# A change to a kernel

A Trainium2 kernel in Tile. Each change is traced through the code before it is run; then its result is given, and at the end why.

## The inputs

From the reference program:

~~~python
D_MODEL = 1024
BATCH = 1
SEQ = 512
DEPTH = 2
GRID_W = 64
CTX_LEN = 256
HEAD_DIM = 64
ROPE_BASE = 10000.0
EPS = 1e-6
NEG_INF = -1e30
Q_BLOCK = 128
MLA_HEADS = 8
MLA_NOPE = 64
MLA_ROPE = 32
MLA_V = 64
MLA_Q_RANK = 256
MLA_KV_RANK = 128
MLA_IN = MLA_Q_RANK + MLA_KV_RANK + MLA_ROPE
NA_HEADS = 8
NA_KR_MAX = 8
NA_KC = 16
NA_CB = 16
NA_KB = 2 * NA_KC
SWA_HEADS = 16
SWA_KV_HEADS = 2
SWA_WINDOW = 128
SWA_BLOCK = 128
D_FF = (-(-8 * D_MODEL // 3) + 255) // 256 * 256
EVEN_IN = MLA_IN + 3 * NA_HEADS * HEAD_DIM
EVEN_OUT = MLA_HEADS * MLA_V + NA_HEADS * HEAD_DIM
ODD_IN = (SWA_HEADS + 2 * SWA_KV_HEADS) * HEAD_DIM
ODD_OUT = SWA_HEADS * HEAD_DIM
N_EVEN = (DEPTH + 1) // 2
N_ODD = DEPTH // 2
kernel_name = 'hybrid_mla_natten_swa_dit'
_drawn_inputs = setup_inputs
def setup_inputs(seed: int = 0) -> dict:
    key = jax.random.key(seed)
    ks = jax.random.split(key, 20)
    nrm = jax.random.normal
    f32 = jnp.float32
    return {
        'x': nrm(ks[0], (BATCH, SEQ, D_MODEL), f32),
        'c': nrm(ks[1], (BATCH, D_MODEL), f32),
        'ctx': nrm(ks[2], (BATCH, CTX_LEN, D_MODEL), f32),
        'c_ctx': nrm(ks[3], (D_MODEL,), f32),
        'mod_w': nrm(ks[4], (DEPTH, D_MODEL, 6 * D_MODEL), f32) * (0.5 * D_MODEL ** -0.5),
        'mod_b': nrm(ks[5], (DEPTH, 6 * D_MODEL), f32) * 0.02,
        'even_w_in': nrm(ks[6], (N_EVEN, D_MODEL, EVEN_IN), f32) * D_MODEL ** -0.5,
        'mla_q_norm': 1.0 + 0.02 * nrm(ks[7], (N_EVEN, MLA_Q_RANK), f32),
        'mla_kv_norm': 1.0 + 0.02 * nrm(ks[8], (N_EVEN, MLA_KV_RANK), f32),
        'mla_w_q_up': nrm(ks[9], (N_EVEN, MLA_Q_RANK, MLA_HEADS * (MLA_NOPE + MLA_ROPE)), f32) * MLA_Q_RANK ** -0.5,
        'mla_w_uk': nrm(ks[10], (N_EVEN, MLA_HEADS, MLA_KV_RANK, MLA_NOPE), f32) * MLA_NOPE ** -0.5,
        'mla_w_uv': nrm(ks[11], (N_EVEN, MLA_HEADS, MLA_KV_RANK, MLA_V), f32) * MLA_KV_RANK ** -0.5,
        'na_rel_bias': 0.2 * nrm(ks[12], (N_EVEN, NA_HEADS, 2 * NA_KR_MAX - 1, 2 * NA_KC - 1), f32),
        'even_w_out': nrm(ks[13], (N_EVEN, EVEN_OUT, D_MODEL), f32) * EVEN_OUT ** -0.5,
        'odd_w_in': nrm(ks[14], (N_ODD, D_MODEL, ODD_IN), f32) * D_MODEL ** -0.5,
        'swa_sinks': nrm(ks[15], (N_ODD, SWA_HEADS), f32),
        'odd_w_out': nrm(ks[16], (N_ODD, ODD_OUT, D_MODEL), f32) * ODD_OUT ** -0.5,
        'ffn_w_gate_up': nrm(ks[17], (DEPTH, D_MODEL, 2 * D_FF), f32) * D_MODEL ** -0.5,
        'ffn_w_down': nrm(ks[18], (DEPTH, D_FF, D_MODEL), f32) * D_FF ** -0.5,
        'final_norm': 1.0 + 0.02 * nrm(ks[19], (D_MODEL,), f32),
    }
def setup_inputs(seed=0):
    import zlib
    import numpy as np
    out = dict(_drawn_inputs(seed))
    spreads = {}
    factors = {'mla_q_norm': 8.0,
     'mla_kv_norm': 8.0,
     'na_rel_bias': 8.0,
     'swa_sinks': 28.791,
     'final_norm': 8.108}
    for name, (base, spread) in spreads.items():
        noise = np.random.default_rng([zlib.crc32(name.encode()), seed]).standard_normal(out[name].shape)
        drawn = base * np.exp(spread * noise) if base else spread * noise
        out[name] = jnp.asarray(drawn.astype(out[name].dtype))
    for name, factor in factors.items():
        out[name] = (out[name] * factor).astype(out[name].dtype)
    return out
~~~

## The kernel

This version passes the check below.

~~~python
from collections import deque
from contextlib import ExitStack, contextmanager
import numpy as np
import concourse.bass as bass
from concourse import mybir
from concourse._compat import with_exitstack
F32 = mybir.dt.float32
F32R = mybir.dt.float32r
AF = mybir.ActivationFunctionType
ALU = mybir.AluOpType
AX = mybir.AxisListType
P = 128
D = 1024
KT = D // P
NL = 512
NX = 256
NT = NL + NX
GW = 64
CB = 16
NBLK = 4
EPS = 1e-6
BIG = -1e30
NFF = 22
CHUNKS = ((0, 6), (6, 6), (12, 5), (17, 5))
MLA_SCALE = 96.0 ** -0.5
LOWEST = -3.0e38
LATS = slice(0, NL)
CTXS = slice(NL, NT)
BUFS = dict(b=24, part=4, st=12, wr=3, wh=3, wl=3, p=8, ph=4, pl=4, sm=10, nb=2)
PBUFS = dict(s=3, t=2, o=1, d=2)
LAG = 1
EV = "ldr"
WHEN = 1
QF = 1
NR = "nb"
LATER = 300
PE_MODS = ((0, 1), (0, 4))
SCALES = (1, 1, 1, 1, 0, 0, 0, 0)
KEEP = 1
OUTQ = 1
E0, E1, EF = 1, 1, 0
ORDER = ("q", "q01", "q2k", "nm")
COPY = ("vva", "vva", "vva")
L3 = 50
SCHED = dict(schedule_with_timeline_sim=True)
TURN = ("t", "ttd", "ttd")
LOWER = 50
HB = 0
HF = 0
LOE = {(0, 2, 0): None, (0, 2, 1): 1, (0, 5, 0): None, (0, 5, 1): 1, (1, 2, 0): None, (1, 2, 1): None, (1, 5, 0): None, (1, 5, 1): None}
PATTERN = ("fbsfbsfbsfs",) * 3
BG = ((1, 2, 1, 1, 0), 4, (2, 0), (0, 0))
STEPS = ((6, 10, 8, 10), 3, 4)
HALVES = (slice(0, 256), slice(256, 512))
SWAP8 = [(i // 16) * 16 + (i % 16 + 8) % 16 for i in range(32)]
SWAP16 = [(i + 16) % 32 for i in range(32)]
def span(n):
    return max(0, n - 1), min(NBLK, n + 2)
@with_exitstack
def hybrid_kernel(ctx: ExitStack, tc, I, out):
    nc = tc.nc
    sb = ctx.enter_context(tc.tile_pool(name="sb", bufs=1))
    ps = ctx.enter_context(tc.tile_pool(name="ps", bufs=1, space=bass.MemoryType.PSUM))
    dr = ctx.enter_context(tc.tile_pool(name="dr", bufs=1, space=bass.MemoryType.DRAM))
    count = [0]
    def T(tag, shape, dt=F32):
        count[0] += 1
        return sb.tile(shape, dt, tag=tag, name=f"{tag}_{count[0]}", bufs=BUFS.get(tag, 1))
    def B(dt=F32, tag="b"):
        return T(tag, [P, NT], dt)
    def PS(tag):
        count[0] += 1
        return ps.tile([P, 512], F32, tag=tag, name=f"ps{tag}_{count[0]}", bufs=PBUFS[tag])
    ring = [0]
    def PG():
        ring[0] += 1
        return PS("stsdtsd"[ring[0] % 7])
    def dma(o, i):
        return nc.sync.dma_start(f(o), f(i))
    V, S, G, PE = nc.vector, nc.scalar, nc.gpsimd, nc.tensor
    def f(ap):
        return ap.bitcast(F32) if ap.dtype == F32R else ap
    def const(name, shape, dt=F32):
        t = T(name if dt is F32 else "nb", shape, F32)
        dma(t, I[name])
        if dt is F32:
            return t
        r = T(name + "_r", shape, dt)
        S.copy(r, t)
        return r
    cond_col, pick = T("cond_col", [P, KT, 32]), T("pick", [P, 2])
    dma(cond_col, I["cond_col"])
    dma(pick, I["pick"])
    cond = T("cond", [P, 2, D])
    X = [B() for _ in range(KT)]
    for k in range(KT):
        dma(X[k][:, LATS], I["xc"][k, :, LATS])
    modb = const("modb", [P, 96])
    ident_r = const("ident", [P, P], F32R)
    def load_cond():
        for v in range(2):
            dma(cond[:, v, :], I["cond"][v].partition_broadcast(P))
            S.activation(cond[:, v, :], cond[:, v, :], AF.Silu)
    ident = f(ident_r)
    eps = T("eps", [P, 1])
    V.memset(eps, EPS)
    ones = T("ones", [P, P])
    V.memset(ones, 1.0)
    zeros = T("zeros", [P, 1])
    G.memset(zeros, 0.0)
    S.activation(cond_col, cond_col, AF.Silu)
    MOD = {}
    dense = [True]
    def mods_pe(l, comp, get):
        one = float(comp in (1, 4))
        for v in range(2):
            MOD[l, comp, v] = T(f"mod{l}{comp}{v}", [P, 8])
        for c in range(4):
            o = get()
            for k in range(KT):
                if k % 2 == 0:
                    w = T("st", [P, 512]) if comp == 1 else T(("ph", "pl")[k // 2 % 2], [P, 512])
                    dma(w, I["mod_wp"][PE_MODS.index((l, comp)), c, k // 2])
                g = slice(32 * (k % 4), 32 * (k % 4) + 32)
                PE.matmul(o[g, :NX], cond_col[:, k], w[:, NX * (k % 2) : NX * (k % 2) + NX], start=k < 4, stop=k > 3)
            t, d = T("p", [P, NX]), get()
            S.copy(t, o[:, :NX])
            for m in range(2):
                PE.matmul(d[:, 2 * m : 2 * m + 2], t[:, m * P : (m + 1) * P], pick, start=True, stop=True)
            for v in range(2):
                r = MOD[l, comp, v][:, 2 * c : 2 * c + 2]
                at = l * 48 + comp * 8 + 2 * c
                V.scalar_tensor_tensor(r, d[:, :4].rearrange("p (m x) -> p m x", x=2)[:, :, v], one,
                                       modb[:, at : at + 2], op0=ALU.add, op1=ALU.add)
                for m in range(2):
                    MOD[l, comp, v, 2 * c + m] = r[:, m : m + 1]
            yield
    def mod_tile(l, comp, m, vecs):
        at, ts, one = l * 48 + comp * 8 + m, {}, float(comp in (1, 4))
        for v in vecs:
            if m == 0:
                MOD[l, comp, v] = T(f"mod{l}{comp}{v}", [P, 8])
            ts[v] = MOD[l, comp, v][:, m : m + 1]
        if dense[0]:
            rs, ws = [], []
            for i in range(2):
                w, c = T(("ph", "pl")[i], [P, 512]), slice(512 * i, 512 * i + 512)
                dma(w, I["mod_w"][at, :, c])
                if 0 in vecs:
                    junk = T("p", [P, 512], mybir.dt.bfloat16)
                    V.tensor_tensor_reduce(out=junk, in0=w, in1=cond[:, 0, c], op0=ALU.mult, op1=ALU.add, scale=1.0,
                                           scalar=ts[0] if i else 0.0, accum_out=ts[0])
                ws.append(w)
            if 0 in vecs:
                V.scalar_tensor_tensor(ts[0], ts[0], one, modb[:, at : at + 1], op0=ALU.add, op1=ALU.add)
                MOD[l, comp, 0, m] = ts[0]
                yield
            if 1 in vecs:
                for i, w in enumerate(ws):
                    rs.append(T("part", [P, 1]))
                    G.tensor_tensor(w, w, cond[:, 1, 512 * i : 512 * i + 512], op=ALU.mult)
                    S.activation(w, w, AF.Identity, accum_out=rs[i])
                V.tensor_tensor(ts[1], rs[0], rs[1], op=ALU.add)
                V.scalar_tensor_tensor(ts[1], ts[1], one, modb[:, at : at + 1], op0=ALU.add, op1=ALU.add)
                MOD[l, comp, 1, m] = ts[1]
                yield
            return
        w = T("wr", [P, D])
        dma(w, I["mod_w"][at])
        for v, t in ts.items():
            junk = T("pl", [P, D], mybir.dt.bfloat16)
            V.tensor_tensor_reduce(out=junk, in0=w, in1=cond[:, v, :], op0=ALU.mult, op1=ALU.add, scale=1.0, scalar=0.0,
                                   accum_out=t)
            V.scalar_tensor_tensor(t, t, one, modb[:, at : at + 1], op0=ALU.add, op1=ALU.add)
            MOD[l, comp, v, m] = t
            yield
    def component(l, comp):
        if (l, comp) in PE_MODS:
            yield from mods_pe(l, comp, PG if dense[0] else PQ)
            return
        for m in range(KT):
            yield from mod_tile(l, comp, m, (0, 1))
    def all_mods():
        for comp in (2, 4, 3, 5):
            yield from component(0, comp)
        for comp in (1, 0):
            yield from component(1, comp)
        for comp in (2, 4, 3, 5):
            for m in range(KT):
                yield from mod_tile(1, comp, m, (0,))
    mods = all_mods()
    def bg(n=1):
        for _ in range(n):
            next(mods, None)
    def mod(*which):
        while which not in MOD:
            bg()
        return MOD[which]
    def load_w(src, kt, m, eng=None, tag=None):
        r = T("wr", [P, kt * m])
        dma(r, src)
        h, lo = (B(F32R, tag)[:, : kt * m] if tag else T(x, [P, kt * m], F32R) for x in ("wh", "wl"))
        S.copy(h, r)
        (G if eng else V).tensor_tensor(lo, r, f(h), op=ALU.subtract)
        return tuple(x.rearrange("p (k m) -> p k m", k=kt) for x in (h, lo))
    def mm3(outs, w, mov, first=True, last=True):
        wh, wl = w
        n = len(mov)
        for o, c in outs:
            for k, (mh, ml) in enumerate(mov):
                PE.matmul(o, wh[:, k], mh[:, c], start=first and k == 0, stop=False)
                PE.matmul(o, wh[:, k], ml[:, c], start=False, stop=False)
                PE.matmul(o, wl[:, k], mh[:, c], start=False, stop=last and k == n - 1)
    def banks(cols, get, rows=P):
        return [(get()[:rows, : c.stop - c.start], c) for c in cols]
    def PQ():
        return PS("d")
    outs = [0, None]
    def PO():
        if PBUFS["o"] > 1:
            return PS("o")[:, :NX]
        outs[0] += 1
        return outs[1][:, HALVES[outs[0] % 2]]
    def split(src, eng=None, dst=None):
        p, n = src.shape
        h, lo = dst or (B(F32R), B(F32R))
        S.copy(h[:p, :n], src)
        (eng or V).tensor_tensor(lo[:p, :n], src, f(h[:p, :n]), op=ALU.subtract)
        return h, lo
    def square_sum(acc, src, c, tag="p", eng=None):
        n = c.stop - c.start
        t = B(tag=tag)
        S.activation(t[:, :n], src[:, c], AF.Square)
        if acc is None:
            return t
        (eng or V).tensor_tensor(acc[:, :n], acc[:, :n], t[:, :n], op=ALU.add)
        return acc
    def rstd(acc, nfeat, c, r, get=PQ, tag="p"):
        n = c.stop - c.start
        m, d = n // P, get()
        col, diag = T("sm", [P, 6, 2]), B(tag=tag)
        col = col.rearrange("p a b -> p (a b)")[:, :m]
        for i in range(m):
            PE.matmul(d[:, i : i + 1], acc[:, i * P : (i + 1) * P], ones[:, :1], start=True, stop=True)
        S.activation(col, d[:, :m], AF.Sqrt, bias=eps, scale=1.0 / nfeat)
        V.reciprocal(col, col)
        V.tensor_tensor(diag[:, :n].rearrange("p (a b) -> p a b", b=P), ident.unsqueeze(1).to_broadcast([P, m, P]),
                        col.unsqueeze(2).to_broadcast([P, m, P]), op=ALU.mult)
        for i in range(0, n, 512):
            w = min(512, n - i)
            d = get()
            PE.matmul(d[:, :w], ones, diag[:, i : i + w], start=True, stop=True)
            S.copy(r[:, c.start + i : c.start + i + w], d[:, :w])
    def rms(srcs, c, r, get=PQ, tag="p"):
        acc = None
        for s in srcs:
            acc = square_sum(acc, s, c, tag)
        rstd(acc, P * len(srcs), c, r, get, tag)
    def modulate(dst, src, k, r, l, comp, v, c, eng=None):
        t = B(tag="p")
        h, lo = dst
        sc, sh = mod(l, comp + 1, v, k), mod(l, comp, v, k)
        V.scalar_tensor_tensor(t[:, c], src[:, c], sc, r[:, c], op0=ALU.mult, op1=ALU.mult)
        S.activation(h[:, c], t[:, c], AF.Identity, bias=sh, scale=1.0)
        V.scalar_tensor_tensor(lo[:, c], t[:, c], sh, f(h[:, c]), op0=ALU.add, op1=ALU.subtract)
    class Norm:
        def __init__(self, src, use, eng=None):
            self.src, self.use, self.eng, self.acc, self.r = src, use, eng, None, None
        def add(self, k, c):
            self.acc = square_sum(self.acc if k else None, self.src[k], c, eng=self.eng)
        def rest(self, acc, c, v):
            self.r = self.r or B(tag=NR)
            rstd(acc, D, c, self.r, PG)
            yield
            for k in range(KT):
                self.use(k, self.r, c, v)
                yield
    def modulated(src, l, comp, eng=None):
        res = []
        def use(k, r, c, v):
            if k == len(res):
                res.append((B(F32R), B(F32R)))
            modulate(res[k], src[k], k, r, l, comp, v, c, eng)
        return Norm(src, use, eng), res
    def rope(dst, src, tabs, swap, scale=1.0, tag="b", eng=None):
        p = src.shape[0]
        x, y = B(tag=tag), B(tag=tag)
        S.activation(x[:p, LATS], src, AF.Copy, scale=scale)
        V.stream_shuffle(y[:p, LATS], x[:p, LATS], mask=swap)
        eng = eng or G
        eng.tensor_tensor(x[:p, LATS], x[:p, LATS], tabs[:p, 0, :], op=ALU.mult)
        eng.tensor_tensor(y[:p, LATS], y[:p, LATS], tabs[:p, 1, :], op=ALU.mult)
        eng.tensor_tensor(dst, x[:p, LATS], y[:p, LATS], op=ALU.add)
    def finish_pair(po, dn, nq):
        rc, hl = T("sm", [P, 6, 2]), T("sm", [P, 6, 4], F32R)
        h, lo = (hl.rearrange("p q (s x) -> p q s x", x=2)[:, :nq, :, x] for x in range(2))
        V.reciprocal(rc[:, :nq], dn[:, :nq])
        V.tensor_copy(h, rc[:, :nq])
        V.tensor_tensor(lo, rc[:, :nq], f(h), op=ALU.subtract)
        for q0, n in ((0, 4), (4, 2))[: 1 if nq == 4 else 2]:
            c = slice(q0 * P, (q0 + n) * P)
            d = PS("t")
            for i in range(n):
                PE.matmul(d[:4, i * P : (i + 1) * P], hl[:, q0 + i, :], ident_r, start=True, stop=True)
            rows = T("pl", [P, 512], F32R)
            S.copy(rows[:4, : n * P], d[:4, : n * P])
            d = PS("t")
            PE.matmul(d[:, : n * P], sel, rows[:4, : n * P], start=True, stop=True)
            V.tensor_tensor(po[:, c], po[:, c], d[:, : n * P], op=ALU.mult)
    turns, phase = [0], [0]
    def copy(dst, src):
        turns[1:] = [turns[1] + 1] if turns[1:] else [1]
        if COPY[phase[0]][turns[1] % len(COPY[phase[0]])] == "v":
            V.tensor_copy(dst, src)
        else:
            S.copy(dst, src)
    def turned(blocks):
        n = len(blocks) * P
        turns[0] += 1
        o = PS(TURN[phase[0]][turns[0] % len(TURN[phase[0]])])
        for i, b in enumerate(blocks):
            PE.transpose(o[:, i * P : (i + 1) * P], b, ident)
        t = T(("ph", "pl")[turns[0] % 2], [P, 512])
        copy(t[:, :n], o[:, :n])
        return t
    def units_of(blocks, qtiles):
        units, cur = [], []
        for kt in sorted({kt for _, kt in blocks}, key=lambda kt: (kt < 4, kt)):
            qs = [q for q in qtiles if (q, kt) in blocks]
            if len(cur) + len(qs) > 4:
                units.append(cur)
                cur = []
            cur += [(kt, q) for q in qs]
        return units + [cur]
    def weighted(o, lanes):
        us = [units_of(blocks, qs) for _, blocks, qs in lanes]
        for n in range(len(us[0])):
            parts = [turned([blocks[q, kt] for kt, q in us[i][n]]) for i, (_, blocks, _) in enumerate(lanes)]
            at = 0
            while at < len(us[0][n]):
                for i, (v, _, qs) in enumerate(lanes):
                    kt, q = us[i][n][at]
                    w = sum(1 for x in us[i][n] if x[0] == kt)
                    r = slice(64 * i, 64 * i + 64)
                    c = slice((q - qs[0]) * P, (q - qs[0] + w) * P)
                    first, last = (n, at) == (0, 0), n == len(us[i]) - 1 and at + w == len(us[i][n])
                    PE.matmul(o[r, c], v(kt), parts[i][:, at * P : (at + w) * P], start=first, stop=last)
                at += w
            yield
    def exps(p, c, nm, dn):
        S.activation(p[:, c], p[:, c], AF.Exp, bias=nm, scale=-1.0, accum_out=dn)
    def take(p, c, s, bias, start, nm):
        V.tensor_tensor_reduce(out=p[:, c], in0=s, in1=bias, op0=ALU.add, op1=ALU.min, scale=-1.0, scalar=start,
                               accum_out=nm)
    class Head:
        def __init__(self, side, scores, v, reach, bias, start, sums, mins):
            self.side, self.scores, self.v, self.reach, self.bias, self.start = side, scores, v, reach, bias, start
            self.dn = lambda q: sums[:, q, side : side + 1]
            self.mx = lambda q: mins[:, q, side : side + 1]
    def latent_lane(h, qs, blocks):
        sc = PS("s")
        for i, n in enumerate(qs):
            h.scores(sc[:, i * NX : (i + 1) * NX], n, CTXS)
        for i, n in enumerate(qs):
            a, z = h.reach(n)
            w = (z - a) * P
            s = PS("s")[:, :w]
            h.scores(s, n, slice(a * P, z * P))
            p = B(tag="p")
            take(p, slice(w, w + NX), sc[:, i * NX : (i + 1) * NX], zeros.to_broadcast([P, NX]), h.start, h.mx(n))
            take(p, slice(0, w), s, h.bias(n), h.mx(n), h.mx(n))
            exps(p, slice(0, w + NX), h.mx(n), h.dn(n))
            for j, kt in enumerate([*range(a, z), 4, 5]):
                blocks[n, kt] = p[:, j * P : (j + 1) * P]
            yield True
    def context_lane(h, qs, blocks):
        sc, p = PS("s"), B(tag="p")
        for i, n in enumerate(qs):
            c = slice(i * NX, (i + 1) * NX)
            h.scores(sc[:, c], n, CTXS)
            take(p, c, sc[:, c], zeros.to_broadcast([P, NX]), -LOWEST, h.mx(n))
            exps(p, c, h.mx(n), h.dn(n))
            for j in range(2):
                blocks[n, 4 + j] = p[:, i * NX + j * P : i * NX + (j + 1) * P]
        yield True
    def job(lanes, use, then=None):
        all_blocks = [{} for _ in lanes]
        for (h, qs), blocks in zip(lanes, all_blocks):
            yield from (latent_lane if qs[0] < 4 else context_lane)(h, qs, blocks)
        yield False
        o = PO()
        yield from weighted(o, [(h.v, blocks, qs) for (h, qs), blocks in zip(lanes, all_blocks)])
        use(o)
        if then:
            beside(then)
    def pair_jobs(hs, po, ctx_q, then):
        for qs in (((4, 5),) if ctx_q else ()) + ((0, 1), (2, 3)):
            c = slice(qs[0] * P, qs[0] * P + NX)
            yield job([(h, qs) for h in hs], lambda o, c=c: S.copy(po[:, c], o), then if qs[0] == 2 else None)
    def head_jobs(h, po, then):
        r = slice(64 * h.side, 64 * h.side + 64)
        for qs in ((4,), (5,)), ((0, 1), (2, 3)):
            def use(o, qs=qs):
                for i, x in enumerate(qs):
                    c = slice(x[0] * P, (x[-1] + 1) * P)
                    S.copy(po[r, c], o[64 * i : 64 * i + 64, : c.stop - c.start])
            yield job([(h, x) for x in qs], use, then if qs[0][0] == 0 else None)
    @contextmanager
    def shifted(by):
        tc.cur_priority += by
        yield
        tc.cur_priority -= by
    side_work, lower = deque(), [LOWER]
    def step(n=1):
        for _ in range(n):
            while side_work:
                try:
                    with shifted(lower[0]):
                        next(side_work[0])
                    break
                except StopIteration:
                    side_work.popleft()
    def drain(gen=None):
        while side_work and (gen is None or gen in side_work):
            step()
    rate, len_jobs = [(0, 0)], [1]
    def attend(jobs, lag=LAG):
        todo = deque()
        outs[1] = PS("o") if PBUFS["o"] == 1 else None
        for j in jobs:
            n, units = rate[0]
            bg(int(len_jobs[0] * units) - int((len_jobs[0] - 1) * units))
            len_jobs[0] += 1
            pattern = PATTERN[phase[0]]
            sides, back, front = pattern.count("s"), todo.popleft() if len(todo) >= lag else None, True
            i = 0
            for x in pattern:
                if x == "s":
                    step((i + 1) * n // sides - i * n // sides)
                    i += 1
                elif x == "f":
                    front = front and next(j)
                elif back:
                    back = None if next(back, back) is back else back
            while front:
                front = next(j)
            if back:
                for _ in back:
                    pass
            todo.append(j)
        for j in todo:
            for _ in j:
                pass
    def new_q():
        return [T("st", [P, NT], F32R) for _ in range(2)]
    def new_k():
        return [(T("st", [P, NT], F32R), T("st", [P, NT], F32R)) for _ in range(2)]
    def put_q(ts, scale):
        def use(src, c):
            for side, t in enumerate(ts):
                r, x = slice(64 * side, 64 * side + 64), slice(64 - 64 * side, 128 - 64 * side)
                if scale is None:
                    S.copy(t[r, c], src[r])
                    G.tensor_tensor(t[x, c], src[r], f(t[r, c]), op=ALU.subtract)
                    continue
                S.activation(t[r, c], src[r], AF.Copy, scale=scale)
                V.scalar_tensor_tensor(t[x, c], src[r], scale, f(t[r, c]), op0=ALU.mult, op1=ALU.subtract)
        return use
    def put_k(ks):
        def use(src, c):
            for side, (k1, k2) in enumerate(ks):
                r, x = slice(64 * side, 64 * side + 64), slice(64 - 64 * side, 128 - 64 * side)
                S.copy(k1[r, c], src[r])
                S.copy(k1[x, c], src[r])
                V.tensor_tensor(k2[r, c], src[r], f(k1[r, c]), op=ALU.subtract)
                V.tensor_tensor(k2[x, c], src[r], f(k1[r, c]), op=ALU.subtract)
        return use
    def put(t, rows=P, scale=1.0):
        def use(src, c):
            S.activation(t[:rows, c], src, AF.Copy, scale=scale)
        return use
    def stacked_scores(t1, ks):
        def scores(o, q, keys):
            x = t1[:, q * P : (q + 1) * P]
            PE.matmul(o, x, ks[0][:, keys], start=True, stop=False)
            PE.matmul(o, x, ks[1][:, keys], start=False, stop=True)
        return scores
    r = B(tag="nb")
    rms(X, LATS, r, lambda: PS("t"))
    A = [(B(F32R), B(F32R)) for _ in range(KT)]
    def load_start(k):
        w = T("wr", [P, 768])
        dma(w, I["w_start"][k])
        return split(w, dst=(T("wh", [P, 768], F32R), T("wl", [P, 768], F32R)))
    def three(o, a, b, first, last):
        PE.matmul(o, a[0], b[0], start=first, stop=False)
        PE.matmul(o, a[0], b[1], start=False, stop=False)
        PE.matmul(o, a[1], b[0], start=False, stop=last)
    def start_products(k, c, ov, oqk):
        w = load_start(k)
        wv = [x[:, :512] for x in w]
        for i, o in enumerate(ov):
            tok = slice(c.start + i * P, c.start + (i + 1) * P)
            three(o, [x[:, tok] for x in A[k]], wv, k == 0, k == KT - 1)
        for i, o in enumerate(oqk):
            three(o, [x[:, 512 + i * P : 640 + i * P] for x in w], [x[:, c] for x in A[k]], k == 0, k == KT - 1)
    def project(src, use, cols=(LATS, CTXS), m=P, every=2, eng=None, w=None, get=PQ):
        w = w or load_w(src, KT, m, eng)
        for c in cols:
            o, _ = banks([c], get, m)[0]
            for k in range(KT):
                mm3([(o, c)], (w[0][:, k : k + 1], w[1][:, k : k + 1]), A[k : k + 1], k == 0, k == KT - 1)
                if k % every == every - 1:
                    yield
            use(o, c)
    def put_vs(vs, kt, o):
        for p in range(4):
            copy(vs[p][:, kt * P : (kt + 1) * P], o[:, p * P : (p + 1) * P])
    def keys_of(v, side):
        return lambda kt: v[:, kt * P + 64 * side : kt * P + 64 * side + 64]
    ov = [PS("s"), PS("s"), PS("s"), PS("t")]
    oqk = [PS("d"), PS("d")]
    turn = [0]
    def PM():
        turn[0] += 1
        return PS("ot"[turn[0] % 2])
    scales = mods_pe(0, 1, PM)
    for k in range(KT):
        for _ in range(SCALES[k]):
            next(scales)
        if k == 0:
            load_cond()
        shift = mod_tile(0, 0, k, (0, 1))
        next(shift)
        modulate(A[k], X[k], k, r, 0, 0, 0, LATS)
        if WHEN == 0:
            next(shift)
        if WHEN == 3 and k:
            next(last)
        last = shift
        start_products(k, LATS, ov, oqk)
        if WHEN == 1:
            next(shift)
    if WHEN == 3:
        next(last)
    sel = const("sel", [4, P], F32R)
    VN = [B() for _ in range(4)]
    sets = [(new_q(), new_k()) for _ in range(2)]
    put_q(sets[0][0], 0.125)(oqk[0], LATS)
    put_k(sets[0][1])(oqk[1], LATS)
    for t in range(4):
        put_vs(VN, t, ov[t])
    first = [project(I["w_in0"][1], put_q(sets[1][0], 0.125)), project(I["w_in0"][5], put_k(sets[1][1]))]
    for g in first:
        for _ in range(4):
            next(g)
    tc.cur_priority += LATER
    for k in range(KT):
        dma(X[k][:, CTXS], I["xc"][k, :, CTXS])
    rms(X, CTXS, r, lambda: PS("t"))
    for k in range(KT):
        modulate(A[k], X[k], k, r, 0, 0, 1, CTXS)
    tc.cur_priority -= LATER
    ov = [PS("s"), PS("s")]
    oqk = [PS("s")[:, :NX], PS("t")[:, :NX]]
    for k in range(KT):
        start_products(k, CTXS, ov, oqk)
    put_q(sets[0][0], 0.125)(oqk[0], CTXS)
    put_k(sets[0][1])(oqk[1], CTXS)
    for t in range(2):
        put_vs(VN, 4 + t, ov[t])
    def beside(gen):
        side_work.append(gen)
        return gen
    def nb_tiles(h):
        ts = [T("nb", [P, 640]) for _ in range(2)]
        for i in range(2):
            dma(ts[i], I["nb"][h, i])
        cut = (slice(0, 256), slice(256, 640), slice(0, 384), slice(384, 640))
        return lambda n: ts[n // 2][:, cut[n]]
    def put_rope(t, tabs, swap, rows=P, scale=1.0, tag="b", eng=None):
        def use(src, c):
            if c is LATS:
                rope(t[:rows, c], src, tabs, swap, scale, tag, eng)
            else:
                S.activation(t[:rows, c], src, AF.Copy, scale=scale)
        return use
    def gained(groups):
        d, m = PQ(), NT // P
        n = m * len(groups)
        col = T("sm", [P, 6, 2]).rearrange("p a b -> p (a b)")[:, :n]
        for i, (tiles, _) in enumerate(groups):
            acc = None
            for t in tiles:
                s = B()
                S.activation(s, t, AF.Square, scale=(P * len(tiles)) ** -0.5)
                if acc is not None:
                    V.tensor_tensor(s, s, acc, op=ALU.add)
                acc = s
            for j in range(m):
                PE.matmul(d[:, i * m + j : i * m + j + 1], acc[:, j * P : (j + 1) * P], ones[:, :1], start=True, stop=True)
        S.activation(col, d[:, :n], AF.Sqrt, bias=eps)
        V.reciprocal(col, col)
        yield
        for i, (tiles, g0) in enumerate(groups):
            diag, r = B(), B()
            V.tensor_tensor(diag.rearrange("p (a b) -> p a b", b=P), ident.unsqueeze(1).to_broadcast([P, m, P]),
                            col[:, i * m : i * m + m].unsqueeze(2).to_broadcast([P, m, P]), op=ALU.mult)
            for c in (LATS, CTXS):
                d = PQ()
                PE.matmul(d[:, : c.stop - c.start], ones, diag[:, c], start=True, stop=True)
                S.copy(r[:, c], d[:, : c.stop - c.start])
            res = []
            for j, t in enumerate(tiles):
                V.scalar_tensor_tensor(t, t, gains[:, g0 + j : g0 + j + 1], r, op0=ALU.mult, op1=ALU.mult)
                res.append(split(t, V))
            groups[i] = res
            yield
    rope0 = const("rope0", [P, 2, NL])
    gains = const("mla_gain", [P, 3])
    ON, lat_raw, kr = [], [None] * 3, []
    def na_operands(p):
        sets.append((new_q(), new_k()))
        yield from project(I["w_in0"][p], put_q(sets[p][0], 0.125))
        yield from project(I["w_in0"][p + 4], put_k(sets[p][1]))
    def latent_raw(i):
        lat_raw[i] = B()
        yield from project(I["w_in0"][8 + i], put(lat_raw[i]))
    def finish(po, sums, nq):
        finish_pair(po, sums, nq)
        yield
    def cut(w, a, m):
        return w[0][:, :, a : a + m], w[1][:, :, a : a + m]
    def up(w, mov, use):
        for c in (LATS, CTXS):
            o = banks([c], PQ)
            mm3(o, w, mov)
            use(*o[0])
            yield
    VM, KR, QR, KA, QA, ready = [], [], [], [], ([], []), []
    kn, qn, wu = [], [], {}
    ROPE, NOPE, USED = (slice(64, 96), slice(32, 64)), (slice(0, 64), slice(64, 128)), (slice(0, 96), slice(0, 128))
    def latent_key():
        kr.append(B())
        yield from project(I["w_kr"], put_rope(kr[0], rope0, SWAP8, 32, tag="p"), m=32)
    def latent_norms():
        groups = [(lat_raw[2:], 2), (lat_raw[:2], 0)]
        yield from gained(groups)
        wu["ckv"], wu["cq"] = groups
    def mla_prepare():
        wu["kv"] = load_w(I["w_ukv"], 2, 512, G)
        w = load_w(I["w_qr"], 2, 256, G)
        wu["qn"] = load_w(I["w_qn"], 2, 512, G)
        KR.extend(split(kr[0][:32, :NT], V))
        VM.extend(B() for _ in range(4))
        yield
        yield from pair_ups(0)
        for i in range(2):
            t = B()
            yield from up(cut(w, i * P, P), wu["cq"], put_rope(t, rope0, SWAP8, scale=MLA_SCALE, eng=V if "r" in EV and i == 0 else None))
            QR.append(split(t, V))
            if i == 0:
                ready.append(latent_operands(0))
    def pair_ups(p):
        kn.append(B())
        qn.append(B())
        wk = wu["kv"]
        yield from up(cut((wk[0][:, 0:1], wk[1][:, 0:1]), p * P, P), wu["ckv"], put(kn[p]))
        yield from up(cut(wu["qn"], p * P, P), wu["cq"], put(qn[p], scale=MLA_SCALE))
        for t0, n in ((0, 4), (4, 2)):
            o = PQ()
            for i in range(n):
                tok = slice((t0 + i) * P, (t0 + i + 1) * P)
                three(o[:, i * P : (i + 1) * P], [x[:, tok] for x in wu["ckv"][0]],
                      [x[:, 1, p * P : (p + 1) * P] for x in wk], True, True)
            copy(VM[p][:, t0 * P : (t0 + n) * P], o[:, : n * P])
            yield
    def latent_operands(h):
        p, s = divmod(h, 2)
        r, u = NOPE[s], USED[s]
        rr = slice(32 * (h % 4), 32 * (h % 4) + 32)
        if p < 2:
            if p == 0:
                KA.append([T("st", [P, NT], F32R) for _ in range(2)])
            QA[s].append([T("st", [P, NT], F32R) for _ in range(2)])
            for t in [*(KA[s] if p == 0 else ()), *QA[s][p]] if s else ():
                (V if "z" in EV else G).memset(f(t[:32]), 0.0)
            if p == 0:
                for i in range(2):
                    V.tensor_copy(KA[s][i][ROPE[s]], KR[i][:32])
        (ka, kc), (qa, qb) = KA[s], QA[s][p % 2]
        for x, (hi, lo) in ((kn[p], (ka, kc)), (qn[p], (qa, qb))):
            S.copy(hi[r], x[r])
            (V if "l" in EV and p < 1 else G).tensor_tensor(lo[r], x[r], f(hi[r]), op=ALU.subtract)
        for t, x in zip((qa, qb), QR[h // 4]):
            if "d" in EV:
                dma(t[ROPE[s]], x[rr])
            else:
                G.dma_start(t[ROPE[s]], x[rr])
        def scores(o, q, keys):
            q = slice(q * P, (q + 1) * P)
            PE.matmul(o, qa[u, q], ka[u, keys], start=True, stop=False)
            PE.matmul(o, qb[u, q], ka[u, keys], start=False, stop=False)
            PE.matmul(o, qa[u, q], kc[u, keys], start=False, stop=True)
        return scores
    def na_jobs():
        for p in range(4):
            if p == 3:
                lower[0] = L3
            gs = []
            for x in ORDER[p]:
                if x == "q":
                    gs = [beside(g) for g in (first if p == 0 else (na_operands(p + 1),))]
                else:
                    beside(latent_raw(int(x)) if x in "012" else {"k": latent_key, "n": latent_norms, "m": mla_prepare}[x]())
            rate[0] = STEPS[0][p], BG[0][p]
            po = B()
            sums, mins = T("sm", [P, 6, 2]), T("sm", [P, 6, 2])
            hs = []
            for s in range(2):
                t1, ks = sets[p]
                hs.append(Head(s, stacked_scores(t1[s], ks[s]), keys_of(VN[p], s), span, nb_tiles(2 * p + s), -LOWEST, sums, mins))
            yield from pair_jobs(hs, po, True, finish(po, sums, 6))
            for g in gs:
                drain(g)
            ON.append(po)
    dense[0] = False
    attend(na_jobs())
    drain()
    OM, O, ONE, OME = [], [], V, (V, V, V, V)
    def mla_jobs():
        phase[0], lower[0] = 1, LOWER
        rate[0] = STEPS[1], BG[0][4]
        ready.append(latent_operands(1))
        for h in range(8):
            p, s = divmod(h, 2)
            if s == 0:
                g = beside(pair_ups(p + 1)) if p < 3 else None
                po = B()
                sums, mins = T("sm", [P, 6, 2]), T("sm", [P, 6, 2])
            yield from head_jobs(Head(s, ready[h], keys_of(VM[p], s), lambda n: (0, 4), lambda n: zeros.to_broadcast([P, NL]),
                                      -LOWEST, sums, mins), po, finish(po, sums, 6) if s else None)
            if s == 0 and g:
                drain(g)
            if h < 6:
                ready.append(latent_operands(h + 2))
            if h == 6:
                O.extend(split(o, ONE) for o in ON)
            if s == 1:
                OM.append(po)
    attend(mla_jobs())
    drain()
    dense[0] = True
    H = []
    for k in range(KT):
        t = B()
        dma(t, I["xc"][k])
        H.append(t)
    O += [split(o, OME[i], (B(F32R, "st"), B(F32R, "st"))) for i, o in enumerate(OM)]
    def add_residual(m, o, l, comp, v, c, dst=None):
        g = mod(l, comp, v, m)
        if dst is None or v:
            V.scalar_tensor_tensor((dst or H[m])[:, c], o, g, H[m][:, c], op0=ALU.mult, op1=ALU.add)
            return
        d = dst[:, c].rearrange("p (r n c) -> p n r c", n=4, r=8)
        for n in range(NBLK):
            b = slice(n * P, (n + 1) * P)
            V.scalar_tensor_tensor(d[:, n], o[:, b].rearrange("p (r c) -> p r c", r=8), g,
                                   H[m][:, b].rearrange("p (r c) -> p r c", r=8), op0=ALU.mult, op1=ALU.add)
    def output(src, mov, l, comp, streams, norm, units, dst=None, keep=False):
        rest, kept = iter(()), []
        for i, (c, v) in enumerate(streams):
            for m in range(KT):
                w = kept[m] if keep and i else load_w(src(m), len(mov), P, LOE[l, comp, i], "b" if keep else None)
                if keep and i == 0:
                    kept.append(w)
                o = banks([c], PG)
                mm3(o, w, mov)
                add_residual(m, o[0][0], l, comp, v, c, dst and dst[m])
                norm.add(m, c)
                next(rest, None)
                bg(units[i])
            for _ in rest:
                pass
            rest = norm.rest(norm.acc, c, v)
        for _ in rest:
            pass
    STREAMS0 = ((LATS, 0), (CTXS, 1))
    STREAMS1 = ((HALVES[0], 0), (HALVES[1], 0))
    norm, a = modulated(H, 0, 3)
    output(lambda m: I["w_out0"][m], O, 0, 2, STREAMS0, norm, BG[2])
    def ffn(l, a, streams, new, norm):
        wide = [c for c, _ in streams] if l == 0 else [LATS]
        for ci, (k0, kc) in enumerate(CHUNKS):
            hs = []
            for j in range(k0, k0 + kc):
                cols = [c for c, _ in streams] if j < 2 else wide
                s = B(tag="p")
                dst = [B(F32R, "st") for i in range(2)]
                og = banks(cols, PG)
                mm3(og, load_w(I["w_gu"][l, j, 0], KT, P), a)
                for o, c in og:
                    S.activation(s[:, c], o, AF.Silu)
                ou = banks(cols, PG)
                mm3(ou, load_w(I["w_gu"][l, j, 1], KT, P), a)
                for o, c in ou:
                    V.tensor_tensor(s[:, c], s[:, c], o, op=ALU.mult)
                    S.copy(dst[0][:, c], s[:, c])
                    V.tensor_tensor(dst[1][:, c], s[:, c], f(dst[0][:, c]), op=ALU.subtract)
                hs.append(dst)
                bg(BG[1])
            src = lambda m: I["w_dn"][l, m, :, k0 * P : (k0 + kc) * P]
            if ci < len(CHUNKS) - 1:
                for m in range(KT):
                    o = banks(wide, PG)
                    mm3(o, load_w(src(m), kc, P), hs)
                    for i, (x, c) in enumerate(o):
                        add_residual(m, x, l, 5, i, c)
            else:
                while new is not None and len(new) < KT:
                    new.append(B())
                output(src, hs, l, 5, streams, norm, BG[3], new, KEEP and new is None)
    new = []
    norm, A = modulated(new, 1, 0, G if E0 else None)
    ffn(0, a, STREAMS0, new, norm)
    H = new
    parked = []
    for k in range(KT):
        t = dr.tile([P, NL], F32, name=f"parked{k}")
        dma(t, H[k][:, LATS])
        parked.append(t)
    rope1 = T("rope0", [P, 2, NL])
    dma(rope1, I["rope1"])
    mask = T("nb", [P, 384])
    dma(mask, I["swa_mask"])
    sink_bc = const("sink_bc", [P, 16])
    sink_neg = T("sink_neg", [P, 16])
    V.tensor_scalar(sink_neg, sink_bc, -1.0, None, op0=ALU.mult)
    sets = {}
    def swa_queries(p, every=1, get=PQ):
        q, sets[p] = B(), new_q()
        yield from project(I["w_in1"][p], put_rope(q, rope1, SWAP16, scale=0.125), (LATS,), every=every, get=get)
        put_q(sets[p], None)(q[:, LATS], LATS)
    k32, v32, KS = B(), B(), new_k()
    kv = [load_w(I["w_in1"][8 + i], KT, P) for i in range(2)]
    kv_use = put_rope(k32, rope1, SWAP16), put(v32)
    for i in range(2):
        beside(project(None, kv_use[i], (LATS,), w=kv[i], get=PG))
    if QF:
        beside(swa_queries(0, get=PG))
    drain()
    for i in range(2):
        beside(project(None, kv_use[i], (CTXS,), w=kv[i], get=PG))
    for p in range(QF, 2):
        beside(swa_queries(p, get=PG))
    drain()
    put_k(KS)(k32, slice(0, NT))
    VS = B()
    for t0, n in ((0, 4), (4, 2)):
        o = PS("t")
        for i in range(n):
            PE.transpose(o[:, i * P : (i + 1) * P], v32[:, (t0 + i) * P : (t0 + i + 1) * P], ident)
        copy(VS[:, t0 * P : (t0 + n) * P], o[:, : n * P])
    def swa_bias(n):
        a, z = span(n)
        return mask[:, (a - n + 1) * P : (z - n + 1) * P]
    OS, O = [], []
    def swa_finish(p, po, sums, mins):
        extra = T("sm", [P, 4, 2])
        for s in range(2):
            S.activation(extra[:, :, s], mins[:, :4, s], AF.Exp, bias=sink_bc[:, 2 * p + s : 2 * p + s + 1], scale=1.0)
        V.tensor_tensor(sums[:, :4], sums[:, :4], extra, op=ALU.add)
        finish_pair(po, sums, 4)
        yield
    def swa_jobs():
        for p in range(8):
            kv = p // 4
            g = beside(swa_queries(p + 2)) if p < 6 else None
            po = B()
            sums, mins = T("sm", [P, 6, 2]), T("sm", [P, 6, 2])
            hs = [Head(s, stacked_scores(sets[p][s], KS[kv]), keys_of(VS, kv), span, swa_bias,
                       sink_neg[:, 2 * p + s : 2 * p + s + 1], sums, mins) for s in range(2)]
            yield from pair_jobs(hs, po, False, swa_finish(p, po, sums, mins))
            if g:
                drain(g)
            OS.append(po)
    phase[0] = 2
    rate[0] = STEPS[2], 0
    attend(swa_jobs())
    drain()
    H = []
    for k in range(KT):
        t = B()
        dma(t[:, LATS], parked[k])
        H.append(t)
    O = [split(o[:, LATS], dst=(B(F32R, "st"), B(F32R))) for o in OS]
    norm, a = modulated(H, 1, 3, G if E1 else None)
    output(lambda m: I["w_out1"][m], O, 1, 2, STREAMS1, norm, (0, 0))
    def finished(m, r, c, v):
        o = B(tag="p")
        V.scalar_tensor_tensor(o[:, c], H[m][:, c], fn[:, m : m + 1], r[:, c], op0=ALU.mult, op1=ALU.mult)
        (nc.sync, nc.scalar)[m % 2 if OUTQ else 0].dma_start(out[m, :, c], o[:, c])
    fn = const("final_norm", [P, 8])
    ffn(1, a, STREAMS1, None, Norm(H, finished, G if EF else None))
def _panels(w, m=P):
    k, n = w.shape
    return np.ascontiguousarray(w.reshape(k // P, P, n // m, m).transpose(2, 1, 0, 3)).reshape(n // m, P, -1)
def _rope_table(pos, half, rep):
    inv = (np.float32(10000.0) ** (-np.arange(0, half, 2, dtype=np.float32) / np.float32(half))).astype(np.float32)
    rows = []
    for x in pos:
        ang = inv[:, None] * x.astype(np.float32)[None, :]
        c, s = np.cos(ang), np.sin(ang)
        rows.append(np.stack([np.concatenate([c, c]), np.concatenate([-s, s])], axis=1))
    return np.ascontiguousarray(np.tile(np.concatenate(rows), (rep, 1, 1)).astype(np.float32))
def _arrange(a):
    t = np.arange(NL)
    n, rr, cc = t // 128, (t // CB) % 8, t % CB
    perm = rr * GW + n * CB + cc
    r = {}
    xc = np.concatenate([a["x"][0][perm], a["ctx"][0]], axis=0)
    r["xc"] = xc.T.reshape(KT, P, NT)
    r["cond"] = np.concatenate([a["c"], a["c_ctx"][None]], axis=0)
    r["cond_col"] = np.pad(r["cond"].reshape(2, KT, P).transpose(2, 1, 0), ((0, 0), (0, 0), (0, 30)))
    w = [a["mod_w"][l, :, c * D : c * D + D].reshape(4, 2, P, 4, NX).transpose(3, 0, 2, 1, 4) for l, c in PE_MODS]
    r["mod_wp"] = np.stack(w).reshape(-1, 4, 4, P, 512)
    r["pick"] = np.arange(P)[:, None] % 32 == np.arange(2)
    r["mod_w"] = a["mod_w"].transpose(0, 2, 1).reshape(96, P, D)
    r["modb"] = a["mod_b"].reshape(96, P).T
    w = a["even_w_in"][0]
    mla, na = w[:, :416], w[:, 416:]
    r["w_in0"] = _panels(np.concatenate([na[:, :1024], mla[:, :384]], axis=1))
    r["w_kr"] = _panels(mla[:, 384:], 32)[0]
    r["w_start"] = np.concatenate([na[:, 1024:], na[:, :128], na[:, 512:640]], axis=1).reshape(KT, P, 768)
    qu = a["mla_w_q_up"][0].reshape(256, 8, 96)
    r["w_qn"] = _panels(qu[:, :, :64].reshape(256, 512), 512)[0]
    r["w_qr"] = _panels(qu[:, :, 64:].reshape(256, 256), 256)[0]
    uk = a["mla_w_uk"][0].transpose(1, 0, 2).reshape(P, 512)
    uv = a["mla_w_uv"][0].transpose(1, 0, 2).reshape(P, 512)
    r["w_ukv"] = np.concatenate([uk, uv], axis=1)
    r["mla_gain"] = np.concatenate([a["mla_q_norm"][0].reshape(2, P), a["mla_kv_norm"]], axis=0).T
    r["rope0"] = _rope_table((perm // GW, perm % GW), 16, 4)
    r["rope1"] = _rope_table((t // GW, t % GW), 32, 2)
    bias = np.pad(a["na_rel_bias"][0], ((0, 0), (0, 0), (0, 1)), constant_values=BIG)
    u = np.arange(P)
    ur, uc = u // CB, u % CB
    tiles = []
    for qb in range(NBLK):
        for kb in range(*span(qb)):
            qc, kc = qb * CB + uc[:, None], kb * CB + uc[None, :]
            start = np.clip(qc - 8, 0, GW - 16)
            ok = (kc >= start) & (kc < start + 16)
            tiles.append(bias[:, ur[None, :] - ur[:, None] + 7, np.where(ok, kc - qc + 15, 31)])
    r["nb"] = np.concatenate(tiles, axis=2).reshape(8, P, 2, 640).transpose(0, 2, 1, 3)
    r["w_out0"] = _panels(np.concatenate([a["even_w_out"][0][512:], a["even_w_out"][0][:512]], axis=0))
    gu = a["ffn_w_gate_up"].reshape(2, KT, P, 2, NFF, P)
    r["w_gu"] = gu.transpose(0, 4, 3, 2, 1, 5).reshape(2, NFF, 2, P, 1024)
    dn = a["ffn_w_down"].reshape(2, NFF, P, KT, P)
    r["w_dn"] = dn.transpose(0, 3, 2, 1, 4).reshape(2, KT, P, NFF * P)
    r["w_in1"] = _panels(a["odd_w_in"][0])
    r["w_out1"] = _panels(a["odd_w_out"][0])
    s = a["swa_sinks"][0]
    r["sink_bc"] = np.tile(s[None], (P, 1))
    d = u[:, None] - u[None, :]
    prev, nxt = np.where(d <= 0, 0, BIG), np.where(d >= 0, 0, BIG)
    r["swa_mask"] = np.concatenate([prev, 0 * d, nxt], axis=1)
    r["final_norm"] = a["final_norm"].reshape(8, P).T
    r["ident"] = np.eye(P)
    r["sel"] = (np.arange(4)[:, None] // 2 == u[None, :] // 64).astype(np.float32)
    return {k: np.ascontiguousarray(x, dtype=np.float32) for k, x in r.items()}
_INS = ['x', 'c', 'ctx', 'c_ctx', 'mod_w', 'mod_b', 'even_w_in', 'mla_q_norm', 'mla_kv_norm', 'mla_w_q_up',
        'mla_w_uk', 'mla_w_uv', 'na_rel_bias', 'even_w_out', 'odd_w_in', 'swa_sinks', 'odd_w_out',
        'ffn_w_gate_up', 'ffn_w_down', 'final_norm']
_OUTS = [((1, 512, 1024), 'float32')]
def kernel(**inputs):
    import numpy as _np
    import concourse.bacc as _bacc
    import concourse.tile as _tile
    from concourse import mybir as _mybir
    from concourse.bass_utils import run_bass_kernel_spmd as _run
    nc = _bacc.Bacc("TRN2", target_bir_lowering=False, num_devices=1)
    arrays, args = {}, {}
    for name, a in _arrange({n: _np.asarray(inputs[n]) for n in _INS}).items():
        arrays[f"in_{name}_dram"] = a
        args[name] = nc.dram_tensor(f"in_{name}_dram", a.shape, _mybir.dt.from_np(a.dtype), kind="ExternalInput").ap()
    out = nc.dram_tensor("out_0_dram", (KT, P, NL), F32, kind="ExternalOutput").ap()
    with _tile.TileContext(nc, **SCHED) as tc:
        hybrid_kernel(tc, args, out)
    r = _run(nc, [arrays], core_ids=[0])
    got = r.results[0]["out_0_dram"].reshape(D, NL)
    return _np.ascontiguousarray(got.T)[None]
~~~

## The check

Each version is built for the chip and then run in the instruction-level simulator with its race detector on. The run must end, and the outputs must be finite and agree with the reference within bounds. A version can fail by a data race, a semaphore race, a deadlock, NaN or inf, wrong values, a read of memory that it has not written, or a refusal by the build. The simulator fills memory that was never written with NaN and refuses most reads of bytes that still belong to an earlier tile. Tile gives a tile its slot at its first write; tiles of one tag take their slots in the order in which the code first writes them, while other ready work may be reordered; a deadlock over slots is found when the kernel is built. The race detector takes semaphore waits and drains, with what follows from them, as order. Queue order serves between TensorE's matmuls and transposes, except in the row-tile case below; on another engine it does not order a compute instruction's write after an earlier compute instruction's read, whatever the distance. It also counts as data races, when nothing orders them, two engines on one PSUM bank and 32-partition quadrant, reads included; two matmuls from different row tiles of one tiling mode into one bank and quadrant; and two Pool instructions in which different Q7 cores both read or both write the same 16 partitions, the cores being counted from each operand's start partition. A wait on an engine's compute instruction covers its earlier compute instructions. Most reads of SBUF or PSUM bytes last written under another tensor's name are refused, padding included.

## Change 1, to the kernel above

~~~diff
--- before.py
+++ after.py
@@ -32,6 +32,8 @@
 EV = "ldr"
 WHEN = 1
 QF = 1
+FIRST = (2,)
+SW = (8, 4) + (4, 3) * 7
 NR = "nb"
 LATER = 300
 PE_MODS = ((0, 1), (0, 4))
@@ -392,7 +394,7 @@
         yield from weighted(o, [(h.v, blocks, qs) for (h, qs), blocks in zip(lanes, all_blocks)])
         use(o)
         if then:
-            beside(then)
+            (side_work.appendleft if phase[0] in FIRST else beside)(then)
     def pair_jobs(hs, po, ctx_q, then):
         for qs in (((4, 5),) if ctx_q else ()) + ((0, 1), (2, 3)):
             c = slice(qs[0] * P, qs[0] * P + NX)
@@ -851,8 +853,6 @@
     drain()
     for i in range(2):
         beside(project(None, kv_use[i], (CTXS,), w=kv[i], get=PG))
-    for p in range(QF, 2):
-        beside(swa_queries(p, get=PG))
     drain()
     put_k(KS)(k32, slice(0, NT))
     VS = B()
@@ -875,17 +875,18 @@
     def swa_jobs():
         for p in range(8):
             kv = p // 4
-            g = beside(swa_queries(p + 2)) if p < 6 else None
+            if p:
+                drain(queries[p])
             po = B()
             sums, mins = T("sm", [P, 6, 2]), T("sm", [P, 6, 2])
             hs = [Head(s, stacked_scores(sets[p][s], KS[kv]), keys_of(VS, kv), span, swa_bias,
                        sink_neg[:, 2 * p + s : 2 * p + s + 1], sums, mins) for s in range(2)]
-            yield from pair_jobs(hs, po, False, swa_finish(p, po, sums, mins))
-            if g:
-                drain(g)
+            for i, j in enumerate(pair_jobs(hs, po, False, swa_finish(p, po, sums, mins))):
+                rate[0] = SW[2 * p + i], 0
+                yield j
             OS.append(po)
     phase[0] = 2
-    rate[0] = STEPS[2], 0
+    queries = [None] + [beside(swa_queries(p)) for p in range(1, 8)]
     attend(swa_jobs())
     drain()
     H = []
~~~

### Trace

1. The hunks in order.
 - Hunk 1 adds the constants `FIRST = (2,)` and `SW`, with 2 + 14 = 16 entries.
 - Hunk 2 makes the `finish` generator of a job go to the front of `side_work` when `phase[0]` is 2.
 - Hunk 3 drops the up-front `swa_queries(1, get=PG)`. Only query 0 is still done early, through `QF`.
 - Hunk 4 makes `swa_jobs` drain `queries[p]` at the start of pair p, instead of starting query p+2 there and draining it at the end. It sets `rate[0]` for each job from `SW`.
 - Hunk 5 removes the fixed rate and queues queries 1 to 7 at once. The tags that queries 1 to 7 touch are `b` (24 slots), `st` (12), `wr`/`wh`/`wl`, and PSUM `d` (2 slots). No operand shape or engine changes.

2. Python plumbing. Is `rate[0]` set before `attend` reads it? The assignment stands before `yield j`, and `attend` reads it after receiving `j`. `pair_jobs(..., False, ...)` yields two jobs, so `2 * p + i` runs 0 to 15 and fits. `queries` is bound before `attend` starts the generator body. Closed.

3. Front insertion. Could `appendleft` land while `step` is running `side_work[0]`, so that `popleft` removes the wrong generator? The call sits in `job` after `use(o)`, and jobs are advanced by `attend`, never inside `step`. Closed.

4. Does `sets[p]` exist when `Head` is made? `drain(queries[p])` steps until that generator has left `side_work`, which happens only on `StopIteration`, after `put_q`. Closed for p = 1 to 7; `sets[0]` comes from the early query.

5. When each query finishes. `project(..., every=1)` yields 8 times; the ninth resume runs `use` (the rope) and `put_q`, and the same `step` goes on to the next generator. The pattern has three `b`, while `weighted` has three units (for example [4,5], [0,1], [2] for queries 0 and 1). So a job's `use` is emitted after the pattern, in `if back:`.
 - Job 0: 8 steps, query 1 at yield 8. Job 1: 4 steps; query 1 ends, query 2 at 4.
 - Job 2: query 2 at 8. Job 3: 3 steps, namely finish 0, then query 2 ends and query 3 is at 1, then 2.
 - Job 4: query 3 at 6. Job 5: finish 1, then 7, 8. Drain at p=3: query 3 ends, query 4 at 1.
 - Jobs 6 and 7: query 4 at 7. Drain at p=4: query 4 ends, query 5 at 1.
 - Jobs 8 and 9: query 5 at 7. Drain at p=5: query 5 ends, query 6 at 1.
 - Jobs 10 and 11: query 6 at 7. Drain at p=6: query 6 ends, query 7 at 1. Query 7 ends in the drain at p=7.

6. Tag `st`. KS holds 4 slots. A set is first written at the end of its query: set 2 in job 3, set 3 before job 6, and so on. Two or three pairs are live at once, so at most 4 + 6 = 10 of 12. Closed.

7. Tag `b` in this phase. Who holds the 24 slots?
 - `A` from `modulated(new, 1, 0, ...)` is `res.append((B(F32R), B(F32R)))` for 8 k, which is 16 tiles. `project` reads them all in every query, so each is held until query 7 has read it.
 - `VS` is 1, held to the last job. `k32` and `v32` are released after `put_k` and the transposes.
 - `po` for each pair is kept in `OS` and read by `split` only after `attend`.
 - A query's rope takes `x, y = B(tag=tag), B(tag=tag)` with tag `b`, then writes `dst`, which lies in `q = B()`. At that write all three are needed together.

8. The sum at each query's end, with the `po` tiles whose first write precedes it in code (`po` of pair p is first written by job 2p's `use`, emitted at the end of job 2p+1).
 - Query 4: `po` 0 to 3. 16 + 1 + 4 + 3 = 24. It just fits.
 - Query 5: `po` 0 to 4, because job 8's `use` came at the end of job 9, before the drain at p=5. 16 + 1 + 5 + 3 = 25. One too many.
 So `x` gets slot 23, `y` slot 24, and `q` of query 5 must wait for a release.

9. Does this count disagree with the passing code? There query 5 ended at the end of p=3, with `po` 0 to 3: 24. Query 6 ended at the end of p=4, with `po` 0 to 4: also 25. But query 7 was then started at p=5, and its eight k steps of matmuls needed only weights and one `d` tile. Past query 6's `q`, everything before that `d` tile in its tag's order was work of job 9, reading sets already made. The scheduler could run query 7 ahead, free all 16 tiles of `A`, and hand a slot to query 6's `q`. The old order thus had an escape, and the count stands.

10. Is there the same escape now for query 5? `A` is freed only when both query 6 and query 7 have read it.
 - Query 6's matmuls take a `d` tile, started in the drain at p=5; that can run. Its `d` is released only by the rope's `S.activation(x...)`, whose `x` is a `b` tile ordered after query 5's `q`. It is stuck, holding one of two `d` slots.
 - Query 7's `d` is first written in the drain at p=6, after jobs 10 and 11 in code. During job 11, job 10's `weighted` calls `turned`, and `TURN[2] = "ttd"` sends every third call to `d`; six calls give two `d` tiles.
 - Those `d` tiles come before query 7's in the tag's order. Their transposes read blocks of job 10, whose scores read `sets[5]`, which `put_q(sets[p], None)(q[:, LATS], LATS)` fills from query 5's `q`.

11. The cycle: query 5's `q` waits for a `b` slot; that needs `A` released, hence query 7's matmuls; those need a `d` tile ordered after job 10's `d` tiles; those need `sets[5]`, hence query 5's `q`. Other releases do not help. `x` and `y` of query 5 are read by the very write that waits. `po` tiles go only after `split(o[:, LATS], dst=(B(F32R, "st"), B(F32R)))`, whose own `b` tiles come later in the order. `VS` is needed by all remaining jobs.

12. Could another order avoid it, say `po` of pair 4 taking its slot after query 5's `q`? First writes within a tag follow code order, and `S.copy(po[:, c], o)` of job 8 precedes the rope of query 5. No schedule removes the 25th tile.

13. Remaining places. Moving `finish_pair` forward keeps its reads of `sums` and `po` after the job that wrote them; Tile tracks these. `sm` tiles per pair are `sums`, `mins`, `extra`, `rc` and `hl`, with finishing now earlier, which shortens their lives. No fault there.

14. Weighing. The operands stay legal, and Tile orders the accesses of the moved work. The slot cycle on `b` and `d` follows from the code order alone and is met when the kernel is built, before any value is computed. The forecast is a deadlock over slots, found while scheduling query 5's rope output.

Verdict before the run: it deadlocks (chance of passing: 6 in 100).

### Result

The version deadlocked.

~~~text
DeadlockException: Deadlock detected!
Tile b_2280_11247 (needed by I-11479, InstTensorTensor from kernel.py::295) is waiting for a slot of tag 'b' of pool 'sb' (bufs=24); all of that tag's slots are held by b_1949_9901, b_1950_9902, b_1957_9933, b_1958_9934, b_1965_9965, b_1966_9966, b_1973_9997, b_1974_9998, b_1981_10029, b_1982_10030, b_1989_10061, b_1990_10062, b_1997_10093, b_1998_10094, b_2000_10099, b_2001_10100, b_2046_10353, b_2050_10365, b_2101_10558, b_2163_10789, b_2225_11023, b_2287_11260, b_2340_11473, b_2341_11474.
Tile wh_2572_12335 (needed by I-12337, InstTensorCopy from kernel.py::205) is waiting for a slot of tag 'wh' of pool 'sb' (bufs=3); all of that tag's slots are held by wh_2408_11726, wh_2562_12266, wh_2567_12300.
Tile wr_2586_12438 (needed by I-12439, InstDMACopy from kernel.py::81) is waiting for a slot of tag 'wr' of pool 'sb' (bufs=3); all of that tag's slots are held by wr_2571_12333, wr_2576_12368, wr_2581_12403.
If the tiles on a line above must be live at the same time, raise bufs= for their tag or give some of them another tag.
  line 988, in kernel: with _tile.TileContext(nc, **SCHED) as tc:
~~~

## Trying a fix

Steps 8 to 11 found this: b_2340_11473 and b_2341_11474 are query 5's `x` and `y`, and b_2280_11247 is its `q`, the 25th tile of 24. A repair can lower that peak; rope temporaries on `p` do so and keep the new order.

~~~diff
--- before.py
+++ after.py
@@ -842,5 +842,5 @@
     def swa_queries(p, every=1, get=PQ):
         q, sets[p] = B(), new_q()
-        yield from project(I["w_in1"][p], put_rope(q, rope1, SWAP16, scale=0.125), (LATS,), every=every, get=get)
+        yield from project(I["w_in1"][p], put_rope(q, rope1, SWAP16, scale=0.125, tag="p"), (LATS,), every=every, get=get)
         put_q(sets[p], None)(q[:, LATS], LATS)
     k32, v32, KS = B(), B(), new_k()
~~~

Tag `b` then needs 23 at query 5 and 24 at query 6; query 7's own earlier matmuls free `A`. At a drain `p` holds one job's 4 blocks plus `x` and `y`, 6 of 8; query 1 makes 7. Query 2 may wait, but only for transposes already emitted in job 3. The remaining risk is a timing-dependent order among Pool instructions or a miscounted slot; a pass is likely. Chance of passing: 82 in 100.

The patched version passed the check.

The run confirms that moving `x` and `y` to `p` removes the shortage; the patched version was not run on a chip. The patch cures the fault for the check and keeps the whole change. It gives up ropes whose temporaries compete only with `b` tiles: they now share the 8 `p` slots with the jobs. Starting query 7 earlier, so that `A` is released sooner, might be another repair; it was not run. "4 blocks" should read 4 tiles: one `p` tile holds several blocks.

## Why change 1 failed

The check's text gives the deciding rule: tiles of one tag are first written in the order of the code, and Tile gives each its slot at that write. The large held set `A` is freed only by the last query's reads. Before the change that query started in pair 5; by step 9's reading it could then run ahead, so order protected the count, not space.

On a chip. The build stops while the instructions are being ordered, so no program exists and nothing reaches a chip.

The trace in hindsight. The forecast was right, and steps 8 and 11 decided it. Step 1 is false in a count: it says "Hunk 5 removes the fixed rate", but the diff prints four hunks, and that edit is in the fourth. The result settles the `b` shortage. The message does not name the `d` link of steps 10 and 11. Step 9's account of how the earlier kernel escapes is an inference about the scheduler; no printed schedule shows it. The patched version passed by lowering the `b` peak, so it tests neither the `d` link nor that escape.

To carry over. When a change moves the last reads of a large held set of tiles later, count that tag's tiles that are first written earlier and still held at each later first write, and check whether the releasing reads can still run without the tile that waits.
